# A change to a kernel

A Trainium2 kernel in raw Bass. Each change is traced through the code before it is run; then its result is given, and at the end why.

## The inputs

From the reference program:

~~~python
D_MODEL = 1024
BATCH = 1
SEQ = 256
DEPTH = 2
HEAD_DIM = 64
N_MIX_HEADS = 12
SWA_KV_HEADS = 3
SWA_WINDOW = 128
DIL_GROUPS = ((128, 1), (512, 4), (2048, 16))
DIL_HEADS = 4
MAX_DIL = 16
N_MEM = 256
MEM_HEADS = 4
BLOCK = 128
N_BUCKETS = 32
MAX_DISTANCE = 2048
D_FF = 3584
N_EXPERTS = 8
TOP_K = 2
EPS = 1e-5
NEG = -1e30
SWA_IN = N_MIX_HEADS * HEAD_DIM + 2 * SWA_KV_HEADS * HEAD_DIM + MEM_HEADS * HEAD_DIM
DIL_IN = len(DIL_GROUPS) * 3 * DIL_HEADS * HEAD_DIM + MEM_HEADS * HEAD_DIM
SWA_CAT = N_MIX_HEADS * HEAD_DIM + MEM_HEADS * HEAD_DIM
DIL_CAT = DIL_HEADS * HEAD_DIM + MEM_HEADS * HEAD_DIM
kernel_name = "hybrid_swa_sink_dilated_moe_trunk"
_drawn_inputs = setup_inputs
def setup_inputs(seed: int = 0) -> dict:
    key = jax.random.key(seed)
    ks = iter(jax.random.split(key, 32))
    f32 = jnp.float32
    n_even, n_odd = (DEPTH + 1) // 2, DEPTH // 2
    def nrm(shape, scale):
        return jax.random.normal(next(ks), shape, f32) * scale
    def gain(shape):
        return 1.0 + nrm(shape, 0.02)
    d = D_MODEL
    return {
        "x": nrm((BATCH, SEQ, d), 1.0),
        "mem": nrm((BATCH, N_MEM, d), 1.0),
        "rel_bias_table": nrm((N_BUCKETS, N_MIX_HEADS), 0.2),
        "mem_norm": gain((d,)),
        "norm_mix": gain((DEPTH, d)),
        "norm_ffn": gain((DEPTH, d)),
        "final_norm": gain((d,)),
        "swa_w_in": nrm((n_even, d, SWA_IN), d ** -0.5),
        "swa_sinks": nrm((n_even, N_MIX_HEADS), 0.5),
        "swa_w_mem_kv": nrm((n_even, d, 2 * MEM_HEADS * HEAD_DIM), d ** -0.5),
        "swa_w_out": nrm((n_even, SWA_CAT, d), SWA_CAT ** -0.5),
        "dil_w_in": nrm((n_odd, d, DIL_IN), d ** -0.5),
        "dil_w_mem_kv": nrm((n_odd, d, 2 * MEM_HEADS * HEAD_DIM), d ** -0.5),
        "dil_w_out": nrm((n_odd, DIL_CAT, d), DIL_CAT ** -0.5),
        "ffn_gate": nrm((n_even, d, D_FF), d ** -0.5),
        "ffn_up": nrm((n_even, d, D_FF), d ** -0.5),
        "ffn_down": nrm((n_even, D_FF, d), D_FF ** -0.5),
        "router": nrm((n_odd, d, N_EXPERTS), d ** -0.5),
        "moe_gate": nrm((n_odd, N_EXPERTS, d, D_FF), d ** -0.5),
        "moe_up": nrm((n_odd, N_EXPERTS, d, D_FF), d ** -0.5),
        "moe_down": nrm((n_odd, N_EXPERTS, D_FF, d), D_FF ** -0.5),
    }
def setup_inputs(seed=0):
    import zlib
    import numpy as np
    out = dict(_drawn_inputs(seed))
    spreads = {}
    factors = {'mem_norm': 6.672,
     'norm_mix': 5.164,
     'final_norm': 7.513,
     'swa_sinks': 6.37,
     'norm_ffn': 3.579}
    for name, (base, spread) in spreads.items():
        noise = np.random.default_rng([zlib.crc32(name.encode()), seed]).standard_normal(out[name].shape)
        drawn = base * np.exp(spread * noise) if base else spread * noise
        out[name] = __import__('jax').numpy.asarray(drawn.astype(out[name].dtype))
    for name, factor in factors.items():
        out[name] = (out[name] * factor).astype(out[name].dtype)
    return out
~~~

## The kernel

This version passes the check below. Parts that the changes do not touch are left out, as marked.

~~~python
from contextlib import ExitStack
import numpy as np
import concourse.bass as bass
from concourse import mybir
F32 = mybir.dt.float32
F32R = mybir.dt.float32r
I32 = mybir.dt.int32
ACT = mybir.ActivationFunctionType
ALU = mybir.AluOpType
AX = mybir.AxisListType
P = 128
D = 1024
SEQ = 256
TILES = SEQ // P
KT = D // P
DFF = 3584
FCH = 512
STEPS = DFF // FCH
FT = FCH // P
NE = 8
HD = 64
NH = 12
# ... lines 23 to 27 left out
RAW = 6
HIS = 4
LOS = 3
UNIT = 2048
SWA_IN = 1408
DIL_IN = 2560
HALF = P // 2
PAIRS = NE // 2
COLS = 2 * NE
RLEN = 3 * P
CHUNKS = (
# ... lines 39 to 44 left out
FFN_UNITS = STEPS * 6
PAIR_UNITS = 2 * FFN_UNITS
ROUNDS = PAIR_UNITS // RAW
def plan_units():
    first, n, ffn = [], 0, None
# ... lines 50 to 55 left out
FIRST, FFN0, MOE0 = plan_units()
C_SI, C_SO, C_DI, C_DO = 2, 5, 7, 12
# ... lines 58 to 98 left out
def by_units_in(w, width):
    e, _, cols = w.shape
# ... lines 101 to 110 left out
def wait(eng, sem, value):
    if not isinstance(value, int) or value > 0:
        eng.wait_ge(sem, value)
def free(ap, *dims):
    return bass.AP(ap.tensor, ap.offset, [list(ap.ap[0])] + [list(d) for d in dims])
def trunk(nc, x, mem, rel_bias_table, mem_norm, norm_mix, norm_ffn, final_norm, swa_w_in, swa_sinks,
# ... lines 117 to 128 left out
    with ctx:
        def sb(name, shape, dt=F32, scope=ctx):
            return scope.enter_context(nc.sbuf_tensor(name, shape, dt))
        def sem(name):
            return ctx.enter_context(nc.semaphore(name))
        raw = sb("raw", [P, RAW, UNIT])
        whi = sb("whi", [P, HIS, UNIT], F32R)
        wlo = sb("wlo", [P, LOS, UNIT], F32R)
        h = sb("h", [P, TILES, D])
# ... lines 138 to 147 stand in the diff
        yhi_b = sb("yhi_b", [P, D], F32R)
        ylo_b = sb("ylo_b", [P, D], F32R)
        mats = sb("mats", [P, 5 * P + 112])
        stats = sb("stats", [P, 272])
        ident, anti, before, ones, iota1 = (mats[:, i * P:(i + 1) * P] for i in range(5))
# ... lines 153 to 155 left out
        mem_gain = stats[:, 128:128 + KT]
        part_sum, part_mean = stats[:, 144:146], stats[:, 148:150]
        ssq, std, rstd = stats[:, 0:12], stats[:, 16:28], stats[:, 32:44]
        with ExitStack() as mix:
# ... lines 160 to 162 left out
            oraw = sb("oraw", [P, TILES, ITEMS, HD], scope=mix)
            sm = sb("sm", [P, 512], scope=mix)
        with ExitStack() as glu:
            thi = sb("thi", [P, FT, SEQ], F32R, scope=glu)
            tlo = sb("tlo", [P, FT, SEQ], F32R, scope=glu)
            silu = sb("silu", [P, TILES, FCH], scope=glu)
            act_h = sb("act_h", [P, TILES, FCH], scope=glu)
            nhi = sb("nhi", [P, TILES, D], F32R, scope=glu)
            nlo = sb("nlo", [P, TILES, D], F32R, scope=glu)
# ... lines 172 to 178 stand in the diff
            both_halves = sb("both_halves", [P, HALF], scope=glu)
            rt = sb("rt", [P, 728], scope=glu)
            rw = sb("rw", [P, KT, NE], scope=glu)
            pos = sb("pos", [P, TILES, COLS], scope=glu)
            comb = sb("comb", [P, TILES, COLS], scope=glu)
            jobs_i = sb("jobs_i", [1, 2 + COLS], I32, scope=glu)
        with ExitStack() as early:
            sb("under_proj", [P, TILES, DIL_IN], scope=early)
            onehot = [sb("onehot0", [33, RLEN], scope=early), sb("onehot1", [99, RLEN], scope=early)]
# ... lines 188 to 192 left out
        ps = ctx.enter_context(nc.psum_tensor("ps", [P, 8, 512], F32))
        x_in, ident_in, const_in, out_done = sem("x_in"), sem("ident_in"), sem("const_in"), sem("out_done")
        first_in, first_hi, first_lo = sem("first_in"), sem("first_hi"), sem("first_lo")
        mem_in = [sem("mem_in0"), sem("mem_in1")]
        onehot_in, table_in, sink_in, rw_in = sem("onehot_in"), sem("table_in"), sem("sink_in"), sem("rw_in")
        gain_in, x_gain_in = [sem("gain_in0"), sem("gain_in1")], sem("x_gain_in")
        mem_gain_in, mem_gain_turned, mem_gain_ready = (
            sem("mem_gain_in"), sem("mem_gain_turned"), sem("mem_gain_ready"))
        eps_set, warm_set = sem("eps_set"), sem("warm_set")
        raw_full = [sem(f"raw_full{i}") for i in range(RAW)]
        hi_ready, lo_ready, units_done = sem("hi_ready"), sem("lo_ready"), sem("units_done")
        table_one, rows_mm, rows_sb, rows_out, bias_in = (
            sem("table_one"), sem("rows_mm"), sem("rows_sb"), sem("rows_out"), sem("bias_in"))
        sq_done, std_done, rstd_done, hn_done = sem("sq_done"), sem("std_done"), sem("rstd_done"), sem("hn_done")
        tr_done, xhi_ready, xlo_ready = sem("tr_done"), sem("xhi_ready"), sem("xlo_ready")
        chunk_done, ev_act, ev_dve, y0_done = sem("chunk_done"), sem("ev_act"), sem("ev_dve"), sem("y0_done")
        qkT_done, qk_ready, s_done, nmr_done, nm_ready = (
            sem("qkT_done"), sem("qk_ready"), sem("s_done"), sem("nmr_done"), sem("nm_ready"))
        p_ready, pT_done, pT_ready, o_done, o_out = (
            sem("p_ready"), sem("pT_done"), sem("pT_ready"), sem("o_done"), sem("o_out"))
        fexp_in, fexp_out, cat_done, heads_mixed = (
            sem("fexp_in"), sem("fexp_out"), sem("cat_done"), sem("heads_mixed"))
        dve_chain = sem("dve_chain")
        g_done, silu_ready, act_ready, t_done, thi_ready, tlo_ready = (
            sem("g_done"), sem("silu_ready"), sem("act_ready"), sem("t_done"), sem("thi_ready"), sem("tlo_ready"))
        zero_set, ffn_added = sem("zero_set"), sem("ffn_added")
        xtf_ready, logit_done, top_in, top_exp, rank_in, rank_done, comb_ready, table_ready = (
# ... lines 220 to 227 stand in the diff
        up_turned, up_added = sem("up_turned"), sem("up_added")
        silu_b, act_b, thi_b, tlo_b = sem("silu_b"), sem("act_b"), sem("thi_b"), sem("tlo_b")
        pairs_ready, y_half = sem("pairs_ready"), sem("y_half")
        yhi_ready, ylo_ready, sc_done, h_added = sem("yhi_ready"), sem("ylo_ready"), sem("sc_done"), sem("h_added")
        part_sq, part_ms = sem("part_sq"), sem("part_ms")
# ... lines 233 to 239 left out
            items[0].append((1152 + m * HD, m * HD, 256 + m * HD))
            items[1].append((2304 + m * HD, m * HD, 256 + m * HD))
        def kv(layer, i, t, col):
            src = proj[:, t, col:col + HD] if i < NH else memkv[:, layer, t, col:col + HD]
# ... lines 244 to 250 stand in the diff
        def normed(k, t):
            return 2 * (k - 1) + t + 1
        def source_norm(c):
# ... lines 254 to 258 left out
        def uses(c, rounds):
# ... lines 260 to 263 left out
        def part(x3, half, t):
# ... lines 265 to 275 left out
        def small_folded(part):
            return ps[:, B_GB, (1 - part) * FT * HALF:(2 - part) * FT * HALF]
        def turned_half(bank, half):
            return ps[:, bank, :].rearrange("p (k t) -> p k t", k=FT)[:, :, half * HALF:(half + 1) * HALF]
        def turned_both(bank):
            return ps[:, bank, :].rearrange("p (k two t) -> p k t two", k=FT, two=2)
        def small_act():
            return small_h[:, 1, :].rearrange("p (k t) -> p k t", k=FT)
        def small_sums(part):
# ... lines 285 to 292 stand in the diff
            col = 768 - CHUNKS[C_SI + 1][3]
            return dst, free(ps[:, 4 + 2 * ((C_SI + 1) % 2) + t, col:col + 1], (HD, 3), (0, 2), (1, HD))
        def span(c):
            for k, (_, width, rows_, _) in enumerate(CHUNKS):
# ... lines 297 to 300 left out
        def _(sp):
            for t in range(TILES):
                sp.dma_start(memx[:, t, :], mem[0, t * P:(t + 1) * P, :]).then_inc(mem_in[t], 16)
            def load(c, rounds, src):
                wait(sp, lo_ready, c + RAW * rounds - RAW + 1)
                dst = raw[:, c % RAW, 0:span(c)].rearrange("p (k f) -> p k f", k=src.shape[-2])
                sp.dma_start(dst, src).then_inc(raw_full[c % RAW], 16)
# ... lines 308 to 369 left out
        def _(pool):
# ... lines 371 to 391 left out
            def load_bias(layer):
                b = bias_rows[layer]
                for n in range(3):
                    src = bass.AP(b.tensor, b.offset + 4 * n * RLEN, [[1, P], [RLEN, 4], [1, SEQ]])
                    pool.dma_start(bias[:, 4 * n:4 * n + 4, :], src).then_inc(bias_in, 16)
# ... lines 397 to 406 left out
        def _(act):
            act.dma_start(mats[:, 0:2 * P], index_mats[:, 0:2 * P]).then_inc(ident_in, 16)
            act.dma_start(gain_rows[:, :], gains[0].rearrange("(k p) -> k p", k=KT)).then_inc(mem_gain_in, 16)
            nxt = [0]
            preloads = [0]
            def cut(c, rounds):
                act.wait_ge(raw_full[c % RAW], 16 * uses(c, rounds))
                wait(act, units_done, c + RAW * rounds - HIS + 1)
                act.activation(whi[:, c % HIS, 0:span(c)], raw[:, c % RAW, 0:span(c)], ACT.Copy).then_inc(hi_ready, 1)
            def cut_upto(n):
                while nxt[0] < n:
                    cut(nxt[0], 0)
                    nxt[0] += 1
# ... lines 420 to 435 left out
            def xT_hi(op, t):
                if (op, t) == (T_FFN0, 0):
                    act.wait_ge(chunk_done, C_SO + 2)
                elif op == T_MIX1:
                    act.wait_ge(units_done, FFN0 + FFN_UNITS - 4)
                elif (op, t) != (T_MIX0, 0):
                    wait(act, units_done, XT_FREE[op])
                for b, half in token_banks(op, t):
                    act.wait_ge(tr_done, TR0[op] + b + 1)
                    act.activation(part(xhi, half, t), four(b), ACT.Copy).then_inc(xhi_ready, 1)
            def mem_hi(half):
                for t in range(TILES):
                    b = 2 * t + half
                    act.wait_ge(tr_done, TR0[T_MEM] + b + 1)
                    for j in range(4):
                        kt = 4 * half + j
# ... lines 452 to 463 left out
            def attention(layer):
                base = ITEMS * layer
                for n in range(ITEMS + 1):
                    if n < ITEMS and n % 2 == 0:
# ... lines 468 to 470 left out
                        act.activation(qk[:, pair % 2, :], ps[:, 0, :], ACT.Copy).then_inc(qk_ready, 1)
# ... lines 472 to 474 left out
                    if n >= 1:
                        i = n - 1
                        bank = score_bank(i)
# ... lines 478 to 493 left out
            def glu_thi(t, ev, unit, dst):
                act.wait_ge(t_done, ev + 1)
                wait(act, units_done, unit)
# ... lines 497 to 501 left out
            act.activation(mem_gain, ps[:, 4, 0:KT], ACT.Copy).then_inc(mem_gain_ready, 1)
# ... lines 503 to 524 left out
            act.wait_ge(units_done, FIRST[C_SI])
            xT_hi(T_MIX0, 0)
            for layer in range(2):
                act.wait_ge(rows_mm, layer + 1)
                act.activation(rows[:, layer, :], ps[0:NH, 4 + layer, 0:RLEN], ACT.Copy, scale=8.0).then_inc(rows_sb, 1)
# ... lines 530 to 594 left out
            def route_turned(t):
                for b, half in token_banks(T_ROUTE, t):
                    act.wait_ge(tr_done, TR0[T_ROUTE] + b + 1)
                    act.activation(part(xtf, half, t), four(b), ACT.Copy).then_inc(xtf_ready, 1)
            def n_hi(t):
                act.wait_ge(hn_done, normed(4, t))
                act.activation(nhi[:, t, :], hn[:, t, :], ACT.Copy).then_inc(nhi_ready, 1)
# ... lines 602 to 606 left out
            n_hi(1)
            preload(ACT.Exp)
            cut_upto(MOE0 + 2)
            cut_upto(MOE0 + 3)
# ... lines 611 to 621 stand in the diff
                act.activation(gate[:, :], ps[:, B_GATE, 0:2], ACT.Copy).then_inc(put_now, 1)
            def y_hi(odd, b):
                dst = (yhi, yhi_b)[odd]
                act.activation(dst[:, b * 512:(b + 1) * 512], ps[:, B_Y[odd][b], :], ACT.Copy, scale=gate[:, odd:odd + 1])\
                    .then_inc(yhi_ready, 1)
            def large_silu(pair, s, unit):
                act.wait_ge(units_done, unit)
                act.activation(silu[:, 0, :], ps[:, B_GA, :], ACT.Silu).then_inc(silu_a, 1)
            def large_thi(pair, s):
                act.wait_ge(turned_a, STEPS * pair + s + 1)
                act.activation(thi[:, :, 0:P], ps[:, B_GA, :].rearrange("p (k t) -> p k t", k=FT), ACT.Copy)\
                    .then_inc(thi_a, 1)
            def sums_of(part, unit):
                act.wait_ge(units_done, unit)
                act.activation(small_sums(part), four((B_UB, B_GB)[part]), ACT.Copy).then_inc(sums_out, 1)
            def small_silu(pair, s):
                act.wait_ge(folded, STEPS * pair + s + 1)
                act.activation(small_h[:, 0, :], small_folded(1), ACT.Silu).then_inc(silu_b, 1)
# ... lines 640 to 651 stand in the diff
                    for b in range(2):
                        y_hi(1, b)
                for i in range(3, 7):
                    cut(MOE0 + i, r)
                large_silu(pair, 0, pair_unit(pair, 3))
# ... lines 657 to 659 left out
                sums_of(0, pair_unit(pair, 5))
# ... lines 661 to 663 left out
                with act.Fori(1, STEPS) as s:
                    c, rs = MOE0 - 4, r + 2 * s
# ... lines 666 to 677 left out
                    for i in range(9, 11):
                        cut(c + i, rs)
                    sums_of(1, unit + 7)
                    for i in range(11, 13):
                        cut(c + i, rs)
                    large_thi(pair, s)
                    cut(c + 13, rs)
                cut(MOE0 + PAIR_UNITS - 2, r)
                small_silu(pair, STEPS - 1)
                if final:
# ... lines 688 to 698 stand in the diff
            with act.Fori(0, middle) as k:
                experts(k + 1)
            experts(middle + 1, final=True)
            preload(ACT.Sqrt)
            act.wait_ge(units_done, pair_unit(middle + 1, PAIR_UNITS - 3))
            for b in range(2):
                y_hi(0, b)
            act.wait_ge(y_half, 1)
            y_hi(1, 0)
            act.wait_ge(units_done, pair_unit(middle + 1, PAIR_UNITS - 1))
# ... lines 709 to 721 left out
        def _(dve):
# ... lines 723 to 728 left out
            def cut(c, rounds):
                dve.wait_ge(hi_ready, c + RAW * rounds + 1)
                wait(dve, units_done, c + RAW * rounds - LOS + 1)
                n = span(c)
                dve.tensor_tensor(wlo[:, c % LOS, 0:n], raw[:, c % RAW, 0:n], whi[:, c % HIS, 0:n].bitcast(F32),
                                  ALU.subtract).then_inc(lo_ready, 1)
            def cut_upto(n):
                while nxt[0] < n:
                    cut(nxt[0], 0)
                    nxt[0] += 1
# ... lines 739 to 743 left out
            def gained(k, t, src, signal, value):
                dve.wait_ge(signal, value)
                wait_gain(k)
                dve.tensor_tensor(hn[:, t, :], src[:, t, :], gain[:, k % 2, :], ALU.mult).then_inc(hn_done, 1)
# ... lines 748 to 763 left out
            def mem_lo(half):
                dve.wait_ge(mem_gain_ready, 1)
                for t in range(TILES):
                    b = 2 * t + half
                    dve.wait_ge(xhi_ready, TILES * half + t + 1)
                    for j in range(4):
                        kt = 4 * half + j
                        cols = slice(t * P, (t + 1) * P)
# ... lines 772 to 775 left out
            def chunk_out(c, dst):
                k = source_norm(c)
                own = rstd[:, 2 * k + 1:2 * k + 2]
                cut_upto(FIRST[c] + CHUNKS[c][2] // 4 + 2)
                dve.wait_ge(rstd_done, 2 * k + 2)
                dve.wait_ge(units_done, FIRST[c] + CHUNKS[c][2] // 4)
                if c == C_SI + 1:
                    dve.tensor_scalar(*keys_twice(1), own, None, ALU.mult)
                dve.tensor_scalar(dst, ps[:, chunk_bank(c, 1), 0:CHUNKS[c][1]], own, None, ALU.mult).then_inc(ev_dve, 1)
            def chunk_add(c, t):
                cols = slice(CHUNKS[c][3], CHUNKS[c][3] + 512)
                if t == 0:
                    dve.wait_ge(chunk_done, c + 1)
                else:
                    dve.wait_ge(units_done, FIRST[c] + CHUNKS[c][2] // 4)
# ... lines 791 to 795 left out
            def attention(layer, factors, weights):
                base = ITEMS * layer
                for n in range(1, ITEMS + 3):
                    i = n - 1
                    if i < ITEMS:
                        dve.wait_ge(s_done, base + i + 1)
                        bank = score_bank(i)
# ... lines 803 to 845 left out
            def factors0():
# ... lines 847 to 854 left out
                dve.tensor_tensor(es, nm2, sink2, ALU.subtract).then_inc(fexp_in, 1)
# ... lines 856 to 892 left out
            def glu_tlo(t, ev, both):
                hi, lo = both
                dve.wait_ge(thi_ready, ev + 1)
                dve.tensor_tensor(lo, ps[:, B_G[t], :].rearrange("p (k t) -> p k t", k=FT), hi.bitcast(F32),
                                  ALU.subtract).then_inc(tlo_ready, 1)
            dve.memset(hn[:, 0, 0:SEQ], 0.0).then_inc(warm_set, 1)
# ... lines 899 to 902 left out
            for j in range(4):
# ... lines 904 to 907 left out
                cols = slice(j * 512, (j + 1) * 512)
                dve.tensor_tensor(wlo[:, 0, cols], raw[:, 0, cols], whi[:, 0, cols].bitcast(F32), ALU.subtract)\
                    .then_inc(first_lo if j < 3 else lo_ready, 1)
# ... lines 911 to 978 left out
            def ffn_add(t):
                if t == 0:
                    dve.wait_ge(y0_done, 1)
                else:
                    dve.wait_ge(units_done, FFN0 + FFN_UNITS)
# ... lines 984 to 1017 left out
            dve.tensor_tensor(both_halves[:, :], ident[:, 0:HALF], ident[:, HALF:P], ALU.add).then_inc(halves_set, 1)
# ... lines 1019 to 1032 left out
            own = free(rt[:, 0:1], (NE, 2), (1, NE), (0, NE))
# ... lines 1034 to 1042 left out
            dve.tensor_tensor(ex, l3, free(top, (1, 2), (0, NE)), ALU.subtract).then_inc(top_in, 1)
# ... lines 1044 to 1058 left out
            link(dve.tensor_tensor(less.rearrange("p (e f) -> p e f", f=NE), free(ordered[:, 0:1], (0, NE), (1, NE)),
                                   free(ordered[:, 0:1], (1, NE), (0, NE)), ALU.is_lt))
            link(dve.tensor_reduce(count_rank, less.rearrange("p (e f) -> p e f", f=NE), AX.X, ALU.add))
            link(dve.tensor_tensor(one3, free(count_rank[:, 0:1], (0, NE), (1, NE)),
                                   free(job_rank[:, 0:1], (1, NE), (0, NE)), ALU.is_equal))
# ... lines 1064 to 1072 stand in the diff
                link(dve.tensor_tensor(number, one3, free(expert_no[:, 0:1], (0, NE), (1, NE)), ALU.mult))
                link(dve.tensor_reduce(rt[:, 528:536], number, AX.X, ALU.add))
                dve.tensor_copy(jobs_i[0:1, 2:2 + NE], rt[0:1, 528:536])
                dve.tensor_copy(jobs_i[0:1, 2 + NE:2 + 2 * NE], rt[0:1, 528:536]).then_inc(table_ready, 1)
# ... lines 1077 to 1085 left out
            def rest_of_jobs():
                load_of_job, over, last_over = rt[:, 536:544], rt[:, 544:552], rt[:, 552:560]
                dve.tensor_tensor(pos[:, :, NE:COLS], pos[:, :, 0:NE], free(room[:, 0:1], (0, 2), (1, NE)), ALU.subtract)
                link(dve.tensor_tensor(load_of, one3, free(counts[:, 0:1], (0, NE), (1, NE)), ALU.mult))
# ... lines 1090 to 1093 left out
                dve.tensor_scalar(rt[:, 561:562], rt[:, 560:561], PAIRS - 2.0, None, ALU.add)
                link(dve.tensor_scalar(rt[:, 562:563], rt[:, 560:561], float(PAIRS), None, ALU.add))
                dve.tensor_copy(jobs_i[0:1, 0:2], rt[0:1, 561:563]).then_inc(pairs_ready, 1)
            def build_pick(pair):
# ... lines 1098 to 1110 stand in the diff
                    dve.wait_ge(yhi_ready, 4 * pair + 2 * odd + 1 + b)
                    dve.scalar_tensor_tensor(lo[:, b * 512:(b + 1) * 512], ps[:, B_Y[odd][b], :], gate[:, odd:odd + 1],
                                             hi[:, b * 512:(b + 1) * 512].bitcast(F32), ALU.mult, ALU.subtract)\
                        .then_inc(ylo_ready, 1)
            def add_scattered(pair):
                for n in range(4):
                    dve.wait_ge(sc_done, 4 * pair + 1 + n)
                    t, b = n // 2, n % 2
                    dve.tensor_tensor(h[:, t, b * 512:(b + 1) * 512], h[:, t, b * 512:(b + 1) * 512],
                                      ps[:, B_SC[n], :], ALU.add).then_inc(h_added, 1)
            def large_mul(pair, s):
                dve.wait_ge(silu_a, STEPS * pair + s + 1)
                dve.tensor_tensor(act_h[:, 0, :], ps[:, B_UA, :], silu[:, 0, :], ALU.mult).then_inc(act_a, 1)
            def large_tlo(pair, s):
                dve.wait_ge(thi_a, STEPS * pair + s + 1)
                dve.tensor_tensor(tlo[:, :, 0:P], ps[:, B_GA, :].rearrange("p (k t) -> p k t", k=FT),
                                  thi[:, :, 0:P].bitcast(F32), ALU.subtract).then_inc(tlo_a, 1)
            def small_up(pair, s):
                dve.wait_ge(up_turned, STEPS * pair + s + 1)
                dve.tensor_reduce(small_act(), turned_both(B_UB), mybir.AxisListType.X, ALU.add).then_inc(up_added, 1)
            def small_mul(pair, s):
                dve.wait_ge(silu_b, STEPS * pair + s + 1)
                dve.wait_ge(up_added, STEPS * pair + s + 1)
                dve.tensor_tensor(small_h[:, 1, :], small_h[:, 1, :], small_h[:, 0, :], ALU.mult)\
                    .then_inc(act_b, 1)
            def small_tlo(pair, s):
                dve.wait_ge(thi_b, STEPS * pair + s + 1)
                dve.tensor_tensor(small_t(1), small_act(), small_t(0).bitcast(F32), ALU.subtract).then_inc(tlo_b, 1)
            def experts(pair, first=False, final=False):
# ... lines 1140 to 1154 left out
                with dve.Fori(1, STEPS) as s:
                    c, rs = MOE0 - 4, r + 2 * s
# ... lines 1157 to 1176 left out
                if final:
                    small_mul(pair, STEPS - 1)
                    cut(MOE0 + PAIR_UNITS - 2, r)
                    small_tlo(pair, STEPS - 1)
                    cut(MOE0 + PAIR_UNITS - 1, r)
                else:
                    cut(MOE0 + PAIR_UNITS - 2, r)
                    small_mul(pair, STEPS - 1)
# ... lines 1185 to 1194 stand in the diff
            dve.wait_ge(pairs_ready, 1)
            middle = dve.value_load(jobs_i[0:1, 0:1], min_val=PAIRS - 2, max_val=2 * PAIRS - 2)
            with dve.Fori(0, middle) as k:
                experts(k + 1)
            experts(middle + 1, final=True)
            for odd in range(2):
                y_lo(middle + 1, odd)
            def add_half(b, t):
                cols = slice(b * 512, (b + 1) * 512)
                dve.wait_ge(sc_done, 4 * middle + 4 + 2 * b + t + 1)
                dve.tensor_tensor(h[:, t, cols], h[:, t, cols], ps[:, B_SC_LAST[2 * t + b], :], ALU.add).then_inc(h_added, 1)
# ... lines 1206 to 1215 left out
        def _(pe):
            def three(dst, ahi, alo, bhi, blo, start, stop):
                pe.matmul(dst, ahi, bhi, start=start, stop=False)
                pe.matmul(dst, ahi, blo, start=False, stop=False)
                return pe.matmul(dst, alo, bhi, start=False, stop=stop)
            def keep_warm(bank, n):
                for _ in range(n):
                    pe.matmul(ps[:, bank, 0:SEQ], ident, mats[:, 0:SEQ], start=True, stop=True)
            def transpose_x(op, t):
                turned = op in (T_CAT0, T_CAT1)
                for b, half in token_banks(op, t):
# ... lines 1227 to 1232 left out
                    for j in range(4):
                        kt = 4 * half + j
                        rows_ = memx if op == T_MEM else hn
                        dst, src = ps[:, b, j * P:(j + 1) * P], rows_[:, t, kt * P:(kt + 1) * P]
# ... lines 1237 to 1241 left out
            def chunk(c, op=None, between=None, by_tile=False, at=0, by_unit=False):
# ... lines 1243 to 1253 left out
                for step, (i, t) in enumerate(order):
                    u = FIRST[c] + i
                    if u > 0:
                        pe.wait_ge(lo_ready, u + 1)
# ... lines 1258 to 1263 left out
                    dst = ps[:, chunk_bank(c, t), 0:width]
                    for j in range(4):
                        kt = 4 * i + j
                        cols = slice(j * width, (j + 1) * width)
                        if u == 0 and j < 3:
                            pe.wait_ge(first_lo, j + 1)
                        elif u == 0:
                            pe.wait_ge(lo_ready, 1)
                        last = three(dst, xhi[:, kt, t * P:(t + 1) * P], xlo[:, kt, t * P:(t + 1) * P],
                                     whi[:, u % HIS, cols], wlo[:, u % LOS, cols], kt == 0, kt == 4 * n_units - 1)
                    if t == TILES - 1:
                        last.then_inc(units_done, 1)
# ... lines 1276 to 1279 left out
            def rest_of_chunk(c, first, end):
                width, u = CHUNKS[c][1], FIRST[c] + 1
                for j in range(first, end):
                    cols = slice(j * width, (j + 1) * width)
                    last = three(ps[:, chunk_bank(c, 1), 0:width], xhi[:, 4 + j, P:2 * P], xlo[:, 4 + j, P:2 * P],
                                 whi[:, u % HIS, cols], wlo[:, u % LOS, cols], False, j == 3)
                if end == 4:
                    last.then_inc(units_done, 1)
            def attention(layer):
                base = ITEMS * layer
                for n in range(ITEMS + 4):
# ... lines 1291 to 1308 left out
                    if 0 <= i < ITEMS and i % 2 == 0:
# ... lines 1310 to 1318 left out
                        for qb in range(TILES):
                            nk = w0 if qb == 0 else SEQ
                            for k in range(2):
                                half = slice(k * HD, (k + 1) * HD)
                                dst = ps[:, score_bank(i + k), qb * w0:qb * w0 + nk]
# ... lines 1324 to 1352 left out
            def in_tile(c, rounds, t, bank, half):
                for j in range(4):
                    kt = 4 * half + j
                    cols = slice(j * FCH, (j + 1) * FCH)
# ... lines 1357 to 1360 left out
            def unit_in(c, rounds, tiles, bank, half, first_tile_done=None):
                pe.wait_ge(lo_ready, c + RAW * rounds + 1)
                for t in range(tiles):
                    last = in_tile(c, rounds, t, bank, half)
                    if first_tile_done is not None and t == 0:
                        last.then_inc(first_tile_done, 1)
                last.then_inc(units_done, 1)
            def out_tile(c, t, half, final, both, begin=False):
                hi, lo = both
                for j in range(2):
                    ft = 2 * half + j
                    for b in range(2):
                        cols = slice(j * D + b * 512, j * D + b * 512 + 512)
# ... lines 1374 to 1376 left out
            def unit_out(c, rounds, operands, half, final=False, begin=False):
                pe.wait_ge(lo_ready, c + RAW * rounds + 1)
                for t, both in enumerate(operands):
                    last = out_tile(c, t, half, final, both, begin)
                last.then_inc(units_done, 1)
# ... lines 1382 to 1401 left out
            pe.transpose(ps[:, 4, 0:KT], gain_rows[:, :], ident[0:KT, 0:KT]).then_inc(mem_gain_turned, 1)
# ... lines 1403 to 1435 left out
            for t in range(TILES):
                for i in range(2):
                    pe.wait_ge(lo_ready, FFN0 + i + 1)
                    pe.wait_ge(xlo_ready, TR0[T_FFN0] + 2 * t + i + 1)
                    last = in_tile(FFN0 + i, 0, t, B_U, i)
                    if t == 1:
                        last.then_inc(units_done, 1)
# ... lines 1443 to 1459 left out
            for t in range(TILES):
                pe.wait_ge(tlo_ready, EV_MOE - 1 + t)
                for i in range(2):
                    u = FFN0 + FFN_UNITS - 2 + i
                    pe.wait_ge(lo_ready, u + 1)
                    last = out_tile(u, t, i, True, turned_last(t))
                    if t == 1:
                        last.then_inc(units_done, 1)
# ... lines 1468 to 1482 left out
            for t in range(TILES):
                for c in (C_DO, C_DO + 1):
                    u = FIRST[c]
                    pe.wait_ge(lo_ready, u + 1)
                    pe.wait_ge(xlo_ready, TR0[T_CAT1] + t + 1)
                    for kt in range(4):
                        cols = slice(kt * 512, (kt + 1) * 512)
# ... lines 1490 to 1492 left out
                    last.then_inc(chunk_done if t == 0 else units_done, 1)
# ... lines 1494 to 1496 left out
            for t in range(TILES):
# ... lines 1498 to 1501 left out
                for kt in range(KT):
                    if kt % 4 == 0:
                        pe.wait_ge(xtf_ready, 2 * t + kt // 4 + 1)
                    last = pe.matmul(ps[:, B_LG[t], 0:NE], xtf[:, kt, t * P:(t + 1) * P], rw[:, kt, :],
                                     start=kt == 0, stop=kt == KT - 1)
            last.then_inc(logit_done, 1)
            keep_warm(7, 5)
            pe.wait_ge(rank_in, 1)
            sel = [rt[:, 336 + NE * t:336 + NE * (t + 1)] for t in range(TILES)]
            pe.matmul(ps[:, B_RANK, 0:NE], before, sel[0], start=True, stop=True)
            pe.matmul(ps[:, B_RANK, NE:2 * NE], ones, sel[0], start=True, stop=False)
# ... lines 1513 to 1539 stand in the diff
                src = ((yhi, ylo), (yhi_b, ylo_b))[odd][lo]
                for t in range(TILES):
                    last = pe.matmul(ps[:, bank[2 * t + b], :], put[:, odd, t * P:(t + 1) * P],
                                     src[:, b * 512:(b + 1) * 512], start=start, stop=stop)
# ... lines 1544 to 1554 left out
            def scatter_last(pair):
                pe.wait_ge(yhi_ready, 4 * pair + 2)
                for b in range(2):
                    place(0, 0, b, B_SC_LAST, True, False)
                pe.wait_ge(ylo_ready, 4 * pair + 2)
                for b in range(2):
                    place(0, 1, b, B_SC_LAST, False, False)
                for b in range(2):
                    pe.wait_ge(yhi_ready, 4 * pair + 3 + b)
# ... lines 1564 to 1575 stand in the diff
                        last = pe.matmul(ps[0:HALF, bank, :], own, lo, start=False, stop=False)
                    else:
                        pe.matmul(ps[0:HALF, bank, :], own, lo, start=False, stop=False)
                        last = pe.matmul(ps[:, bank, :], both, hi, start=False, stop=True)
                last.then_inc(units_done, 1)
            def small_products(c, half, j, b, stop, begin=False):
                ft = 2 * half + j
                cols = slice(j * D + b * 512, j * D + b * 512 + 512)
# ... lines 1584 to 1589 left out
            def small_out(c, rounds, half, final=False, begin=False):
                pe.wait_ge(lo_ready, c + RAW * rounds + 1)
                for j in range(2):
                    for b in range(2):
                        last = small_products(c, half, j, b, final and half == 1 and j == 1, begin)
                last.then_inc(units_done, 1)
            def small_out_by_halves(c, rounds):
                for i in range(2):
                    pe.wait_ge(lo_ready, c + i + RAW * rounds + 1)
                    for b in range(2):
                        for j in range(2):
                            last = small_products(c + i, i, j, b, i == 1 and j == 1)
                        if b == 1:
                            last.then_inc(units_done, 1)
# ... lines 1604 to 1615 left out
            def large_t(pair, s):
                pe.wait_ge(act_a, STEPS * pair + s + 1)
                for j in range(FT):
                    last = pe.transpose(ps[:, B_GA, j * P:(j + 1) * P], act_h[:, 0, j * P:(j + 1) * P], ident)
                last.then_inc(turned_a, 1)
            def large_out(c, rounds, half, final=False, begin=False):
                unit_out(c, rounds, [(thi[:, :, 0:P], tlo[:, :, 0:P])], half, final, begin)
# ... lines 1623 to 1632 stand in the diff
                    small_in(MOE0 + 4 + i, r, B_UB, i)
                large_t(pair, 0)
                for i in range(2):
                    small_in(MOE0 + 6 + i, r, B_GB, i)
                if not first:
                    pe.wait_ge(h_added, 4 * pair)
                put_turned(pair)
                fold(pair, 0)
# ... lines 1641 to 1653 stand in the diff
                    if begin:
                        pe.wait_ge(put_now, 2 * pair + 2)
                    for i in range(2):
                        large_out(c + 8 + i, rs, i, begin=begin)
                    large_t(pair, s)
                    pe.wait_ge(tlo_b, STEPS * pair + s)
                    for i in range(2):
                        small_out(c + 10 + i, rs, i, begin=begin)
                    fold(pair, s)
                step(1, True)
# ... lines 1664 to 1684 stand in the diff
            middle = pe.value_load(jobs_i[0:1, 0:1], min_val=PAIRS - 2, max_val=2 * PAIRS - 2)
            with pe.Fori(0, middle) as k:
                experts(k + 1)
            experts(middle + 1, final=True)
            scatter_last(middle + 1)
# ... lines 1690 to 1710 left out
~~~

## The check

Each version is built for the chip and then run in the instruction-level simulator with its race detector on. The run must end, and the outputs must be finite and agree with the reference within bounds. A version can fail by a data race, a semaphore race, a deadlock, NaN or inf, wrong values, a read of memory that it has not written, or a refusal by the build. The simulator fills memory that was never written with NaN and refuses most reads of bytes that still belong to an earlier tile.

## Change 1, to the kernel above

~~~diff
--- before.py
+++ after.py
@@ -138,10 +138,11 @@
         hn = sb("hn", [P, TILES, D])
         with ExitStack() as attending:
             qk = sb("qk", [P, 2, 512], scope=attending)
-        xhi = sb("xhi", [P, KT, SEQ], F32R)
         with ExitStack() as attending:
+            sb("under_xhi", [P, KT, SEQ], scope=attending)
             probsT = sb("probsT", [P, 2, 512], scope=attending)
-        xlo = sb("xlo", [P, KT, SEQ], F32R)
+        xx = sb("xx", [P, 2, KT, SEQ], F32R)
+        xhi, xlo = xx[:, 0, :, :], xx[:, 1, :, :]
         gain = sb("gain", [P, 2, D])
         with ExitStack() as until_routing:
             memkv = sb("memkv", [P, 2, TILES, 512], scope=until_routing)
@@ -172,7 +173,6 @@
             yhi = sb("yhi", [P, D], F32R, scope=glu)
             ylo = sb("ylo", [P, D], F32R, scope=glu)
             zero = sb("zero", [P, 512], F32R, scope=glu)
-            pick = sb("pick", [P, TILES, 2, P], F32R, scope=glu)
             small_h = sb("small_h", [P, 2, FT * HALF], scope=glu)
             put = sb("put", [P, 2, SEQ], F32R, scope=glu)
             gate = sb("gate", [P, 2], scope=glu)
@@ -220,8 +220,8 @@
             sem("xtf_ready"), sem("logit_done"), sem("top_in"), sem("top_exp"), sem("rank_in"), sem("rank_done"),
             sem("comb_ready"), sem("table_ready"))
         nhi_ready, nlo_ready = sem("nhi_ready"), sem("nlo_ready")
-        pick_ready, gx_done, put_done, gxhi, gxlo, put_now = (
-            sem("pick_ready"), sem("gx_done"), sem("put_done"), sem("gxhi"), sem("gxlo"), sem("put_now"))
+        pick_ready, gx_done, put_done, gx_out, put_now = (
+            sem("pick_ready"), sem("gx_done"), sem("put_done"), sem("gx_out"), sem("put_now"))
         silu_a, act_a, turned_a, thi_a, tlo_a = (
             sem("silu_a"), sem("act_a"), sem("turned_a"), sem("thi_a"), sem("tlo_a"))
         halves_set, sums_out, folded = sem("halves_set"), sem("sums_out"), sem("folded")
@@ -244,7 +244,8 @@
             return src
         B_U, B_G, B_Y = (0, 1), (2, 3), ((4, 5), (6, 7))
         B_UA, B_GA, B_UB, B_GB = 0, 2, 1, 3
-        B_X, B_PUT, B_GATE, B_SC, B_SC_LAST = (0, 1, 2, 3), 4, 5, (4, 5, 6, 7), (0, 1, 2, 3)
+        B_X, B_X_FIRST = (0, 2, 1, 3, 0, 2, 1, 3), (0, 2, 1, 3, 4, 6, 5, 7)
+        B_PUT, B_GATE, B_SC, B_SC_LAST = 4, 5, (4, 5, 6, 7), (0, 1, 2, 3)
         B_LG, B_RANK = (4, 6), 5
         def score_bank(i):
             return (3, 5, 4)[i % 3]
@@ -285,8 +286,13 @@
             return (act_h, silu)[part][:, 1, :].rearrange("p (k t) -> p k t", k=FT)
         def pair_unit(pair, i):
             return MOE0 + PAIR_UNITS * pair + i + 1
-        def two(bank):
-            return ps[:, bank, :].rearrange("p (k t) -> p k t", k=2)
+        GX = 2 * P + 2 * HALF
+        gathered = free(xx[:, 0, 0, 0:1], (GX, KT), (1, GX))
+        LARGE_HI, LARGE_LO = slice(0, P), slice(P + 2 * HALF, GX)
+        SMALL_HI, SMALL_BOTH = slice(P, P + HALF), slice(P, P + 2 * HALF)
+        pick = free(xx[:, 1, KT // 2, 0:1], (P + 3 * HALF, TILES), (1, P + 3 * HALF))
+        def picks_of(t, odd):
+            return pick[:, t, HALF:HALF + P] if odd == 0 else pick[:, t, HALF + P:3 * HALF + P]
         K2 = SWA_IN
         def keys_twice(t):
             dst = free(proj[:, t, K2:K2 + 1], (2 * HD, 3), (HD, 2), (1, HD))
@@ -611,11 +617,10 @@
             act.wait_ge(top_in, 1)
             act.activation(rt[:, 160:176], rt[:, 160:176], ACT.Exp).then_inc(top_exp, 1)
             preload(ACT.Silu)
-            def gather_hi(pair):
-                for b in range(4):
-                    act.wait_ge(gx_done, 4 * pair + b + 1)
-                    act.activation(xhi[:, 2 * b:2 * b + 2, 0:P + HALF], two(B_X[b])[:, :, 0:P + HALF], ACT.Copy)\
-                        .then_inc(gxhi, 1)
+            def gather_out(pair, n, banks=B_X):
+                act.wait_ge(gx_done, 4 * pair + n + 1)
+                src = free(ps[:, banks[2 * n], 0:1], (1024, 2), (1, GX))
+                act.activation(gathered[:, 2 * n:2 * n + 2, :], src, ACT.Copy).then_inc(gx_out, 1)
             def put_out(pair):
                 act.wait_ge(put_done, pair + 1)
                 act.activation(put[:, :, :].rearrange("p o t -> p (o t)"), ps[:, B_PUT, :], ACT.Copy).then_inc(put_now, 1)
@@ -640,12 +645,16 @@
             def small_thi(pair, s):
                 act.wait_ge(act_b, STEPS * pair + s + 1)
                 act.activation(small_t(0), small_act(), ACT.Copy).then_inc(thi_b, 1)
+            def next_rows(pair):
+                for n in range(1, 3):
+                    gather_out(pair + 1, n)
+                act.wait_ge(units_done, pair_unit(pair, PAIR_UNITS - 3))
+                for b in range(2):
+                    y_hi(0, b)
+                gather_out(pair + 1, 3)
             def experts(pair, first=False, final=False):
                 r = ROUNDS * pair
                 if not first:
-                    act.wait_ge(units_done, pair_unit(pair - 1, PAIR_UNITS - 3))
-                    for b in range(2):
-                        y_hi(0, b)
                     cut(MOE0 + 1, r)
                     cut(MOE0 + 2, r)
                     act.wait_ge(units_done, pair_unit(pair - 1, PAIR_UNITS - 1))
@@ -688,11 +697,13 @@
                     small_thi(pair, STEPS - 1)
                     cut(MOE0 + PAIR_UNITS - 1, r)
                 else:
+                    gather_out(pair + 1, 0)
                     cut(MOE0 + PAIR_UNITS - 1, r)
                     small_thi(pair, STEPS - 1)
                     cut(MOE0 + PAIR_UNITS, r)
-                    gather_hi(pair + 1)
-            gather_hi(0)
+                    next_rows(pair)
+            for n in range(4):
+                gather_out(0, n, B_X_FIRST)
             experts(0, first=True)
             act.wait_ge(pairs_ready, 1)
             middle = act.value_load(jobs_i[0:1, 0:1], min_val=PAIRS - 2, max_val=2 * PAIRS - 2)
@@ -1064,9 +1075,10 @@
             link(dve.tensor_tensor(place, twice, free(rt[:, 368:369], (NE, 2), (0, NE), (1, NE)), ALU.mult))
             link(dve.tensor_reduce(pos[:, :, 0:NE], place, AX.X, ALU.add))
             def make_pick(t, col):
-                dve.tensor_scalar(pick[:, t, 0, :], iota1, pos[:, t, col(0)], None, ALU.is_equal).then_inc(pick_ready, 1)
-                dve.tensor_scalar(pick[:, t, 1, :].rearrange("p (r s) -> p r s", r=2), free(iota1[:, 0:1], (0, 2), (1, HALF)),
-                                  pos[:, t, col(1)], None, ALU.is_equal).then_inc(pick_ready, 1)
+                dve.tensor_scalar(free(pick[:, t, 0:1], (HALF + P, 2), (HALF, 2), (1, HALF)),
+                                  free(iota1[:, 0:1], (0, 2), (0, 2), (1, HALF)), pos[:, t, col(1)], None,
+                                  ALU.is_equal).then_inc(pick_ready, 1)
+                dve.tensor_scalar(picks_of(t, 0), iota1, pos[:, t, col(0)], None, ALU.is_equal).then_inc(pick_ready, 1)
             for t in range(TILES):
                 make_pick(t, lambda odd: slice(odd, odd + 1))
             def expert_numbers():
@@ -1098,13 +1110,6 @@
                 dve.wait_ge(put_done, pair)
                 for t in range(TILES):
                     make_pick(t, lambda odd: bass.ds(2 * pair + odd, 1))
-            def gather_lo(pair):
-                for b in range(4):
-                    dve.wait_ge(gxhi, 4 * pair + b + 1)
-                    k = slice(2 * b, 2 * b + 2)
-                    dve.tensor_tensor(xlo[:, k, 0:P], two(B_X[b])[:, :, 0:P], xhi[:, k, 0:P].bitcast(F32), ALU.subtract)
-                    dve.tensor_tensor(xhi[:, k, P + HALF:2 * P], two(B_X[b])[:, :, P + HALF:2 * P],
-                                      xhi[:, k, P:P + HALF].bitcast(F32), ALU.subtract).then_inc(gxlo, 1)
             def y_lo(pair, odd):
                 hi, lo = ((yhi, ylo), (yhi_b, ylo_b))[odd]
                 for b in range(2):
@@ -1185,10 +1190,7 @@
                     cut(MOE0 + PAIR_UNITS - 1, r)
                     small_tlo(pair, STEPS - 1)
                     cut(MOE0 + PAIR_UNITS, r)
-                    gather_lo(pair + 1)
             expert_numbers()
-            cut_upto(MOE0 + 2)
-            gather_lo(0)
             cut_upto(MOE0 + 3)
             combine_gates()
             experts(0, first=True)
@@ -1513,27 +1515,25 @@
             pe.matmul(ps[:, B_RANK, NE:2 * NE], before, sel[1], start=False, stop=True).then_inc(rank_done, 1)
             pe.matmul(ps[:, B_RANK + 2, 0:NE], ones, sel[0], start=True, stop=False)
             pe.matmul(ps[:, B_RANK + 2, 0:NE], ones, sel[1], start=False, stop=True).then_inc(rank_done, 1)
-            def gather(pair, first=False):
+            def gather(pair, kts, banks=B_X):
                 pe.wait_ge(pick_ready, 4 * pair + 4)
-                for kt in range(KT):
-                    dst = ps[:, B_X[kt // 2], kt % 2 * SEQ:(kt % 2 + 1) * SEQ]
-                    for n, (t, part) in enumerate([(t, part) for t in range(TILES) for part in (nhi, nlo)]):
-                        last = pe.matmul(dst, part[:, t, kt * P:(kt + 1) * P], pick[:, t, :, :], start=n == 0, stop=n == 3)
+                for kt in kts:
+                    for part, picks, dst in ((nhi, slice(HALF, 2 * P), slice(0, GX // 2)),
+                                             (nlo, slice(0, GX // 2), slice(GX // 2, GX))):
+                        for t in range(TILES):
+                            last = pe.matmul(ps[:, banks[kt], dst], part[:, t, kt * P:(kt + 1) * P], pick[:, t, picks],
+                                             start=t == 0, stop=t == 1)
                     if kt % 2 == 1:
                         last.then_inc(gx_done, 1)
-                    if kt == 1 and not first:
-                        pe.wait_ge(up_added, STEPS * pair)
-                    if kt == KT - 3 and not first:
-                        pe.wait_ge(act_b, STEPS * pair)
             def put_turned(pair):
                 for odd in range(2):
                     for t in range(TILES):
                         pe.transpose(ps[:, B_PUT, odd * SEQ + t * P:odd * SEQ + (t + 1) * P],
-                                     pick[:, t, odd, :].bitcast(F32), ident)
+                                     picks_of(t, odd).bitcast(F32), ident)
                 pe.wait_ge(comb_ready, 1)
                 for odd in range(2):
                     for t in range(TILES):
-                        last = pe.matmul(ps[:, B_GATE, odd:odd + 1], pick[:, t, odd, :].bitcast(F32),
+                        last = pe.matmul(ps[:, B_GATE, odd:odd + 1], picks_of(t, odd).bitcast(F32),
                                          comb[:, t, bass.ds(2 * pair + odd, 1)], start=t == 0, stop=t == 1)
                 last.then_inc(put_done, 1)
             def place(odd, lo, b, bank, start, stop):
@@ -1564,12 +1564,20 @@
                     place(1, 0, b, B_SC_LAST, False, False)
                     pe.wait_ge(ylo_ready, 4 * pair + 3 + b)
                     place(1, 1, b, B_SC_LAST, False, True)
+            def large_in(c, rounds, bank, half):
+                pe.wait_ge(lo_ready, c + RAW * rounds + 1)
+                for j in range(4):
+                    kt = 4 * half + j
+                    cols = slice(j * FCH, (j + 1) * FCH)
+                    last = three(ps[:, bank, :], gathered[:, kt, LARGE_HI], gathered[:, kt, LARGE_LO], whi[:, c % HIS, cols],
+                                 wlo[:, c % LOS, cols], kt == 0, kt == KT - 1)
+                last.then_inc(units_done, 1)
             def small_in(c, rounds, bank, half):
                 pe.wait_ge(lo_ready, c + RAW * rounds + 1)
                 for j in range(4):
                     kt = 4 * half + j
                     cols = slice(j * FCH, (j + 1) * FCH)
-                    both, own = xhi[:, kt, P:2 * P], xhi[:, kt, P:P + HALF]
+                    both, own = gathered[:, kt, SMALL_BOTH], gathered[:, kt, SMALL_HI]
                     hi, lo = whi[:, c % HIS, cols], wlo[:, c % LOS, cols]
                     if kt < KT - 1:
                         pe.matmul(ps[:, bank, :], both, hi, start=kt == 0, stop=False)
@@ -1623,10 +1631,10 @@
             def experts(pair, first=False, final=False):
                 r = ROUNDS * pair
                 for i in range(2):
-                    pe.wait_ge(gxlo, 4 * pair + 2 * i + 2)
-                    unit_in(MOE0 + i, r, 1, (B_UA,), i)
+                    pe.wait_ge(gx_out, 4 * pair + (3 + i if not first else 2 + 2 * i))
+                    large_in(MOE0 + i, r, B_UA, i)
                 for i in range(2):
-                    unit_in(MOE0 + 2 + i, r, 1, (B_GA,), i)
+                    large_in(MOE0 + 2 + i, r, B_GA, i)
                 if not first:
                     scatter(pair - 1)
                 for i in range(2):
@@ -1641,13 +1649,13 @@
                 def step(s, begin=False):
                     c, rs = MOE0 - 4, r + 2 * s
                     for i in range(2):
-                        unit_in(c + i, rs, 1, (B_UA,), i)
+                        large_in(c + i, rs, B_UA, i)
                     pe.wait_ge(up_added, STEPS * pair + s)
                     for i in range(2):
                         small_in(c + 2 + i, rs, B_UB, i)
                     pe.wait_ge(tlo_a, STEPS * pair + s)
                     for i in range(2):
-                        unit_in(c + 4 + i, rs, 1, (B_GA,), i)
+                        large_in(c + 4 + i, rs, B_GA, i)
                     pe.wait_ge(act_b, STEPS * pair + s)
                     for i in range(2):
                         small_in(c + 6 + i, rs, B_GB, i)
@@ -1664,21 +1672,31 @@
                 with pe.Fori(2, STEPS) as s:
                     step(s)
                 pe.wait_ge(tlo_a, STEPS * pair + STEPS)
-                for i in range(2):
-                    large_out(MOE0 + PAIR_UNITS - 4 + i, r, i, True)
                 if not final:
-                    gather(pair + 1)
+                    gather(pair + 1, (0, 1))
+                large_out(MOE0 + PAIR_UNITS - 4, r, 0, True)
+                if not final:
+                    pe.wait_ge(up_added, STEPS * pair + STEPS)
+                    gather(pair + 1, (2,))
+                large_out(MOE0 + PAIR_UNITS - 3, r, 1, True)
+                if not final:
+                    pe.wait_ge(act_b, STEPS * pair + STEPS)
+                    gather(pair + 1, (3,))
+                    pe.wait_ge(gx_out, 4 * pair + 4 + 1)
+                    gather(pair + 1, (4, 5))
                 pe.wait_ge(tlo_b, STEPS * pair + STEPS)
                 if final:
                     small_out_by_halves(MOE0 + PAIR_UNITS - 2, r)
                 else:
-                    for i in range(2):
-                        small_out(MOE0 + PAIR_UNITS - 2 + i, r, i, True)
+                    small_out(MOE0 + PAIR_UNITS - 2, r, 0, True)
+                    pe.wait_ge(gx_out, 4 * pair + 4 + 2)
+                    gather(pair + 1, (6, 7))
+                    small_out(MOE0 + PAIR_UNITS - 1, r, 1, True)
             pe.wait_ge(nlo_ready, 2)
             pe.wait_ge(zero_set, 2)
             pe.wait_ge(halves_set, 1)
             keep_warm(6, 2)
-            gather(0, first=True)
+            gather(0, range(KT), B_X_FIRST)
             keep_warm(6, 1)
             experts(0, first=True)
             pe.wait_ge(pairs_ready, 1)
~~~

### Trace

1. The diff, hunk by hunk.
 - SBUF: `xhi` and `xlo` become halves of one `xx` [P,2,KT,SEQ]; `under_xhi` pads `probsT`.
 - The separate `pick` buffer goes.
 - Semaphores `gxhi`, `gxlo` become `gx_out`.
 - Banks: `B_X` becomes eight entries, `B_X_FIRST = (0, 2, 1, 3, 4, 6, 5, 7)`.
 - `two` goes; `gathered`, `pick`, the slices and `picks_of` are views of `xx`.
 - ACT: `gather_hi` becomes `gather_out`, plus `next_rows`, with y_hi(0, b) moved into it; the calls move.
 - DVE: `make_pick` writes four blocks, then the large pick; `gather_lo` and its calls go.
 - PE: `gather` takes a list of kt and uses one bank per kt; `put_turned` uses `picks_of`; `large_in` is new; `small_in` reads `gathered`; `experts` has new waits and interleaved gathers; the first gather passes `B_X_FIRST`.

2. Layout of `xx`. A partition has 2*8*256 = 4096 elements. `gathered` covers 8*384 = 3072, from 0 to 3071. `pick` starts at 2048 + 4*256 = 3072 and covers 2*320 = 640, ending at 3711. They are disjoint and inside the tensor. `under_xhi` is 8192 bytes, so `probsT` starts where the `xlo` half starts and lies under it as before. SBUF shrinks by the 2048 bytes of the old pick.

3. Does writing `pick` hurt a late reader of `xlo` kt 4 to 6? The first `make_pick` takes its operand from `pos`, which comes from ranks made by PE matmuls that signal `rank_done`. Those are issued after the C_DO matmuls. The Trainium skill states that matmuls complete in program order, so the `xlo` reads are over provided that DVE waits for the ranks; that wait is in a part left out.

4. Pick contents. The first instruction writes blocks at 0, 64, 192 and 256, each 64 wide, with the small pick. The second writes 64:192 with the large one. Final row: small at 0:64, large at 64:192, small at 192:256, small at 256:320. `picks_of(t, 0)` is 64:192 and `picks_of(t, 1)` is 192:320, the old two copies. The second write overlaps the first at 64:128 on one engine. The Trainium skill says VectorE's queue is strict FIFO, and that its hazard without a semaphore is a read after a write; this is write after write, and no read is between. Low suspicion. `pick_ready` still gains 2 per tile, so 4 per pair, matching `4 * pair + 4`.

5. Gather columns. `nhi` with 64:256 gives large then small in bank columns 0:192. `nlo` with 0:192 gives small then large in columns 192:384. So LARGE_HI = 0:128, SMALL_HI = 128:192, SMALL_BOTH = 128:256 and LARGE_LO = 256:384 match. The second group's start=True clears bits over the bank but not data, and the first group has already finished, so columns 0:192 survive. 384 columns fit in a bank of 512. A one-hot pick passes hi and lo through, so no second split is needed.

6. `gather_out` source: step 1024 is two banks. n = 0 reads banks 0 and 2; n = 1 reads 1 and 3. With `B_X_FIRST`, n = 2 reads 4 and 6; n = 3 reads 5 and 7. `gx_done` rises at odd kt, so n waits for 1, 2, 3, 4. The counts match the bank pairs.

7. First gather, with its PE neighbours:
 - `keep_warm(6, 2)`
 - `gather(0, range(KT), B_X_FIRST)`
 - `keep_warm(6, 1)`
 
 Before it: banks 5 and 7 held ranks and 4 and 6 logits, whose values feed the picks awaited by `pick_ready`. The leading keep_warm is earlier in PE order than the gather and is overwritten by start=True.
 
 After it: does the trailing keep_warm touch a gather bank? `keep_warm` does `pe.matmul(ps[:, bank, 0:SEQ], ident, mats[:, 0:SEQ], start=True, stop=True)`, which writes bank 6, columns 0:256. Bank 6 is `B_X_FIRST[5]`, the result of kt = 5. Before the change the gather used banks 0 to 3, so bank 6 was spare. Now it holds live data.

8. Is there any wait between that matmul and ACT's read? ACT reads bank 6 in `gather_out(0, 2, B_X_FIRST)`, after `act.wait_ge(gx_done, 3)`. PE raises gx_done to 3 after kt 5, issues the eight matmuls of kt 6 and 7, then the keep_warm. The first PE wait on `gx_out` is inside `experts(0, first=True)`, after the keep_warm. Nothing makes PE wait for ACT, and nothing makes ACT finish before PE. The two accesses are unordered, and they share a bank and all quadrants.

9. Timing of that pair. ACT must copy n = 0 and n = 1 first, 768 elements per partition each, at 0.833 ns per element plus a fixed cost, so over 0.8 µs apiece. PE can reach the keep_warm before ACT reaches n = 2. Then `gathered` for kt = 5 would receive `ident.T @ mats[:, 0:256]` in columns 0:256, finite but wrong. The missing ordering exists on either timing.

10. Remaining waits, pair 0. `large_in(MOE0)` writes bank 0 after gx_out ≥ 2 and reads kt 0 to 3; `MOE0+1` waits for 4. Banks 4 to 7 are reused only after that 4. These close.

11. Later pairs. kt 0 and 1 use banks 0 and 2 after `tlo_a`, which follows the DVE reads. kt 2 uses bank 1 after `up_added`; kt 3 uses bank 3 after `act_b`. kt 4 and 5 wait `4 * pair + 5`, the copy of n = 0; kt 6 and 7 wait `4 * pair + 6`. The next pair waits for +3 and +4 of its own base: n = 2 frees bank 0 and supplies kt 4 and 5 early, n = 3 supplies kt 6 and 7. ACT overwrites `gathered` only once gx_done shows that all earlier `large_in` and `small_in` are over.

12. Deadlock? ACT does gather_out(pair+1, 0), needing kt 0 and 1, issued before `large_out`. Its cuts at PAIR_UNITS-1 and PAIR_UNITS need units already reached by PE. n = 1 and 2 need kt 2 to 5, issued before the small outs. The wait for unit PAIR_UNITS-3 is met by the second `large_out`; n = 3 needs kt 7, which waits only for n = 1. No cycle shows.

13. Weighing. The layout, the column slices, the later-pair bank reuse and the ring of waits hold. The fault met first, and present on every schedule, is the trailing `keep_warm(6, 1)` writing bank 6 while ACT's copy of kt 5 is pending. Wrong values would follow from it, but the race detector should report the unordered PSUM accesses first. The forecast is a data race on PSUM bank 6.

Verdict before the run: it fails with a data race (chance of passing: 4 in 100).

### Result

The version failed with a data race.

~~~text
RaceCondition: Single-core race (core 0)
WRITE(xx) without proper synchronization with prior op WRITE(xx) which is DVE instruction #420, but this WRITE is only synchronized with DVE instructions through #419.
Prior Instruction I-2797 : DVE TensorScalarPtr wait:S[dve_chain]>=31 out=[dt.float32r@xx_set+3072:[[4096, 128], [192, 2], [1, 128]]] in=[dt.float32@mats_set+512:[[752, 128], [0, 2], [0, 2], [1, 64]], dt.float32@pos_set+1:[[32, 128], [1, 1]]] op0=AluOpType.is_equal reverse0=False op1=AluOpType.bypass reverse1=False apply_transpose=False is_tensor_scalar_addr=False is_scalar_tensor_tensor=False is_tensor_tensor_scan=False negate_second_output=False  update:S[pick_ready]++1
Current Instruction I-2798 : DVE TensorScalarPtr out=[dt.float32r@xx_set+3136:[[4096, 128], [1, 128]]] in=[dt.float32@mats_set+512:[[752, 128], [1, 128]], dt.float32@pos_set:[[32, 128], [1, 1]]] op0=AluOpType.is_equal reverse0=False op1=AluOpType.bypass reverse1=False apply_transpose=False is_tensor_scalar_addr=False is_scalar_tensor_tensor=False is_tensor_tensor_scan=False negate_second_output=False  update:S[pick_ready]++1
~~~

## Trying a fix

The message names two VectorE writes of `make_pick` for tile 0. I-2797, the prior instruction #420, starts at element 3072 with two runs of 128, 192 apart, so it fills 3072:3200 and 3264:3392. I-2798 starts at 3136 and fills 3136:3264. Both write 3136:3200, and I-2798 is synchronized only through #419. The new `(HALF + P, 2), (HALF, 2)` pattern set this off: its block at 64 belongs to the large pick. Queue order does not order the two completions, contrary to step 4. A repair needs a wait, an explicit drain or disjoint writes; disjoint writes need no count for the pair. Separately, as step 7 found, `keep_warm(6, 1)` overwrites live bank 6. All eight banks are live there, so it has to follow the first copy and use bank 0.

~~~diff
--- before.py
+++ after.py
@@ -1076,6 +1076,7 @@
             link(dve.tensor_reduce(pos[:, :, 0:NE], place, AX.X, ALU.add))
             def make_pick(t, col):
-                dve.tensor_scalar(free(pick[:, t, 0:1], (HALF + P, 2), (HALF, 2), (1, HALF)),
-                                  free(iota1[:, 0:1], (0, 2), (0, 2), (1, HALF)), pos[:, t, col(1)], None,
+                dve.tensor_scalar(pick[:, t, 0:HALF], iota1[:, 0:HALF], pos[:, t, col(1)], None, ALU.is_equal)
+                dve.tensor_scalar(free(pick[:, t, HALF + P:HALF + P + 1], (HALF, 2), (1, HALF)),
+                                  free(iota1[:, 0:1], (0, 2), (1, HALF)), pos[:, t, col(1)], None,
                                   ALU.is_equal).then_inc(pick_ready, 1)
                 dve.tensor_scalar(picks_of(t, 0), iota1, pos[:, t, col(0)], None, ALU.is_equal).then_inc(pick_ready, 1)
@@ -1698,5 +1699,6 @@
             keep_warm(6, 2)
             gather(0, range(KT), B_X_FIRST)
-            keep_warm(6, 1)
+            pe.wait_ge(gx_out, 1)
+            keep_warm(0, 1)
             experts(0, first=True)
             pe.wait_ge(pairs_ready, 1)
~~~

Each tile's pick is now written as 0:64, 192:320 and 64:192, with no byte written twice, and `pick_ready` still rises by two. The first write carries no increment, but later writes of the same queue do, as with `jobs_i`. The warm matmul writes bank 0 only after its copy, before `large_in` restarts that bank. The wait adds no cycle, since that copy needs only kt 0 and 1. Left-out lines around `build_pick` and later pairs remain the main risk. Chance of passing: 80 in 100.

The patched version passed the check.

The pass confirms that disjoint picks clear the reported race. It does not prove the bank 6 hunk, which no run tested alone, and the patched version was not run on a chip. The patch cures the overlap at the cost of a third pick write per tile. The warm matmul now leaves bank 6 to the third copy and writes bank 0 after the first copy; bank 2, which the first copy also frees, would have served too. The try's sentence that queue order does not order the two completions goes too far: the first pick write carries no increment, and the check accepted a later increment of the same queue for it. What the message finds unordered is the second write against the first on the same bytes. By that rule a wait between the two pick writes of change 1 would also clear the report, but no run tried it.

## Why change 1 failed

The message gives the rule: a VectorE write over the previous VectorE instruction's bytes must be synchronized with it. Before change 1, separate blocks of `pick` protected these lines.

Harm on a chip is unclear: the Trainium skill's VectorE page says that the next op waits until the pipe empties, that an op which is not held starts earlier, and that the flush is no data-visibility fence; the stale data that it reports were measured for a read after a write.

The trace in hindsight. The forecast was right that a data race would fail the run, but by a wrong cause: step 13 blamed bank 6.
- Step 4 computed the overlap at 64:128 and dropped it as "Low suspicion"; the checker rejects that write after write.
- Step 13, "The fault met first": the run stopped at the pick writes instead. Its weighing does not name that overlap of the two pick writes.
- Step 12, kt 7 "waits only for n = 1": it also stands behind `pe.wait_ge(tlo_b, STEPS * pair + STEPS)` and a `small_out` waiting on `lo_ready`. No cycle follows.

The `keep_warm(6, 1)` race of steps 7 and 8 follows from the printed lines, but the failing run stopped before it could confirm it, and the patched version moved that call in the same try. Step 3 rested partly on left-out lines.

To carry over. When the output of a VectorE write is widened or moved, expand it and the output of the write next to it on that queue to element ranges. Treat a shared range as a race for this checker unless the later write waits for the earlier one to complete, even if the overwrite is intended.
